# A change to a kernel

A Trainium2 kernel in Tile. Each change is traced through the code before it is run; then its result is given, and at the end why.

## The inputs

From the reference program:

~~~python
D_MODEL = 1024
BATCH = 1
SEQ = 256
DEPTH = 1
HEAD_DIM = 64
MOBA_HEADS = 8
MOBA_WIDTH = MOBA_HEADS * HEAD_DIM
MOBA_BLOCK = 256
MOBA_TOPK = 3
MOBA_Q_CHUNK = 16
DIFF_HEADS = 4
DIFF_QK_DIM = HEAD_DIM
DIFF_V_DIM = 2 * HEAD_DIM
DIFF_WIDTH = DIFF_HEADS * DIFF_V_DIM
MIX_WIDTH = MOBA_WIDTH + DIFF_WIDTH
IN_SPLITS = (MOBA_WIDTH, MOBA_WIDTH, MOBA_WIDTH,
             DIFF_HEADS * 2 * DIFF_QK_DIM, DIFF_HEADS * 2 * DIFF_QK_DIM, DIFF_WIDTH)
IN_COLS = sum(IN_SPLITS)
ATTN_Q_BLOCK = 128
ROPE_THETA = 10000.0
EPS = 1e-6
NEG_INF = -1e30
PEER_HEADS = 8
PEER_NKEYS = 128
PEER_EXPERTS = PEER_NKEYS * PEER_NKEYS
PEER_DK = 256
PEER_HALF = PEER_DK // 2
PEER_TOPK = 16
PEER_TOK_CHUNK = 128
kernel_name = "hymba_moba_diffattn_peer_layer"
_drawn_inputs = setup_inputs
def setup_inputs(seed: int = 0) -> dict:
    key = jax.random.key(seed)
    ks = jax.random.split(key, 20)
    f32 = jnp.float32
    def nrm(k, shape, scale):
        return jax.random.normal(k, shape, f32) * scale
    def gain(k, shape):
        return 1.0 + 0.01 * jax.random.normal(k, shape, f32)
    L = DEPTH
    return {
        "x": jax.random.normal(ks[0], (BATCH, SEQ, D_MODEL), f32),
        "attn_norm": gain(ks[1], (L, D_MODEL)),
        "w_in": nrm(ks[2], (L, D_MODEL, IN_COLS), D_MODEL ** -0.5),
        "q_norm_moba": gain(ks[3], (L, HEAD_DIM)),
        "k_norm_moba": gain(ks[4], (L, HEAD_DIM)),
        "q_norm_diff": gain(ks[5], (L, 2, DIFF_QK_DIM)),
        "k_norm_diff": gain(ks[6], (L, 2, DIFF_QK_DIM)),
        "lambda_q1": nrm(ks[7], (L, DIFF_QK_DIM), 0.1),
        "lambda_k1": nrm(ks[8], (L, DIFF_QK_DIM), 0.1),
        "lambda_q2": nrm(ks[9], (L, DIFF_QK_DIM), 0.1),
        "lambda_k2": nrm(ks[10], (L, DIFF_QK_DIM), 0.1),
        "moba_out_gain": gain(ks[11], (L, MOBA_HEADS, HEAD_DIM)),
        "diff_out_gain": gain(ks[12], (L, DIFF_HEADS, DIFF_V_DIM)),
        "w_out": nrm(ks[13], (L, MIX_WIDTH, D_MODEL), MIX_WIDTH ** -0.5),
        "ffn_norm": gain(ks[14], (L, D_MODEL)),
        "peer_query": nrm(ks[15], (L, D_MODEL, PEER_HEADS * PEER_DK), D_MODEL ** -0.5),
        "peer_sub_keys": nrm(ks[16], (L, PEER_HEADS, 2, PEER_NKEYS, PEER_HALF), PEER_HALF ** -0.5),
        "peer_down": nrm(ks[17], (L, PEER_EXPERTS, D_MODEL), D_MODEL ** -0.5),
        "peer_up": nrm(ks[18], (L, PEER_EXPERTS, D_MODEL), (PEER_HEADS * PEER_TOPK) ** -0.5),
    }
def setup_inputs(seed=0):
    import zlib
    import numpy as np
    out = dict(_drawn_inputs(seed))
    spreads = {}
    factors = {'attn_norm': 4.422,
     'q_norm_moba': 8.0,
     'k_norm_moba': 8.0,
     'q_norm_diff': 8.0,
     'k_norm_diff': 8.0,
     'lambda_k1': 29.152,
     'lambda_q2': 26.11,
     'lambda_k2': 38.515,
     'moba_out_gain': 50.525,
     'diff_out_gain': 64.0,
     'ffn_norm': 64.0,
     'lambda_q1': 8.0}
    for name, (base, spread) in spreads.items():
        noise = np.random.default_rng([zlib.crc32(name.encode()), seed]).standard_normal(out[name].shape)
        drawn = base * np.exp(spread * noise) if base else spread * noise
        out[name] = __import__('jax').numpy.asarray(drawn.astype(out[name].dtype))
    for name, factor in factors.items():
        out[name] = (out[name] * factor).astype(out[name].dtype)
    return out
~~~

## The kernel

This version passes the check below. Lines that stand in the diff are not repeated here, as marked.

~~~python
import math
from contextlib import ExitStack
import numpy as np
import concourse.bass as bass
import concourse.tile as tile
from concourse import mybir
from concourse._compat import with_exitstack
FT = mybir.dt.float32
BF = mybir.dt.bfloat16
I32 = mybir.dt.int32
U32 = mybir.dt.uint32
AF = mybir.ActivationFunctionType
OP = mybir.AluOpType
AX = mybir.AxisListType
PSUM = bass.MemoryType.PSUM
P = 128
T = 256
NT = 2
D = 1024
KC = D // P
HD = 64
EPS = 1e-6
NKEY = 128
TOPK = 16
PH = 8
# ... lines 26 to 47 stand in the diff
        hs = []
        for hf in range(2):
            w = wts.tile([P, KC // 2, 512], FT, name="w")
# ... lines 51 to 87 stand in the diff
        V.tensor_scalar(v, ssq, 1.0 / mean, EPS, op0=OP.mult, op1=OP.add)
        V.tensor_scalar(dst.bitcast(I32), v.bitcast(I32), 1, None, op0=OP.arith_shift_right)
        V.tensor_scalar(dst.bitcast(I32), dst.bitcast(I32), -1, 0x5F3759DF, op0=OP.mult, op1=OP.add)
        for _ in range(3):
            V.tensor_tensor(a, dst, v, op=OP.mult)
            V.scalar_tensor_tensor(a, a, -0.5, dst, op0=OP.mult, op1=OP.mult)
# ... lines 94 to 195 stand in the diff
                V.tensor_reduce(m, pss[par], axis=AX.X, op=OP.max)
                V.tensor_scalar(m, m, -scale, None, op0=OP.mult)
                for j in range(hb):
                    hd = b0 + 2 * j + par
                    S.activation(ex[:, hd], pss[par][:, j], AF.Exp, scale=scale, bias=mx[:, hd:hd + 1],
                                 accum_out=z[:, hd:hd + 1])
        rz = small.tile([P, 8], FT, name="rz")
        V.reciprocal(rz, z)
        if grp == DIFF:
            cf = small.tile([P, 4], FT, name="cf")
            rzv = rz.rearrange("p (h m) -> p h m", m=2)
            V.tensor_scalar(cf, rzv[:, :, 1], nlam, None, op0=OP.mult)
            for h in range(4):
# ... lines 209 to 234 stand in the diff
            S.copy(o, po)
            V.tensor_scalar(sq, o, 2.0 ** 67, -2.0 ** 67, op0=OP.min, op1=OP.max)
            S.activation(sq, sq, AF.Square, scale=2.0 ** -8)
            V.tensor_reduce(ss, sq, axis=AX.X, op=OP.add)
            fin = small.tile([P, nm], FT, name="fin")
            V.tensor_scalar(fin, ss, 2.0 ** 112, None, op0=OP.is_lt)
            V.tensor_scalar(ss, ss, 2.0 ** 112, None, op0=OP.min)
            rsqrt(rs, ss, nm, dv * 2.0 ** -16)
            V.tensor_tensor(rs, rs, fin, op=OP.mult)
        else:
            V.tensor_tensor(o, po, bc(rz, dv), op=OP.mult)
            S.activation(sq, o, AF.Square)
            V.tensor_reduce(ss, sq, axis=AX.X, op=OP.add)
            rsqrt(rs, ss, nm, dv)
        c0 = 512 * (1 - grp)
# ... lines 250 to 396 stand in the diff
    import concourse.bacc as bacc
    from concourse.bass_utils import run_bass_kernel_spmd
    f = lambda a: np.asarray(a)
    x2d = f(x)[0]
    order = [3, 4, 0, 1, 5, 2]
    win = f(w_in)[0].reshape(KC, P, 6, 512).transpose(2, 1, 0, 3)[order]
    wout = f(w_out)[0].reshape(KC, P, 2, 512).transpose(2, 1, 0, 3)
# ... lines 404 to 409 stand in the diff
    og = np.concatenate([f(moba_out_gain).reshape(-1), f(diff_out_gain).reshape(-1)])
    inv = 1.0 / (np.float32(10000.0) ** (np.arange(0, HD, 2, dtype=np.float32) / np.float32(HD)))
    ang = np.arange(T, dtype=np.float32)[:, None] * inv[None, :].astype(np.float32)
# ... lines 413 to 418 stand in the diff
        ("an", f(attn_norm)[0].reshape(KC, P).T),
        ("fn", f(ffn_norm)[0]),
        ("win", win),
        ("qkg", qkg),
        ("lam", lam),
        ("og", og),
        ("wout", wout),
# ... lines 426 to 432 stand in the diff
    for name, a in ins:
# ... lines 434 to 441 stand in the diff
~~~

## The check

Each version is built for the chip and then run in the instruction-level simulator with its race detector on. The run must end, and the outputs must be finite and agree with the reference within bounds. A version can fail by a data race, a semaphore race, a deadlock, NaN or inf, wrong values, a read of memory that it has not written, or a refusal by the build. The simulator fills memory that was never written with NaN and refuses most reads of bytes that still belong to an earlier tile. Tile gives a tile its slot at its first write; tiles of one tag take their slots in the order in which the code first writes them, while other ready work may be reordered; a deadlock over slots is found when the kernel is built.

## Change 1, to the kernel above

~~~diff
--- before.py
+++ after.py
@@ -26,22 +26,35 @@
 NSEL = PH * TOPK
 NEG = -1e30
 LAM0 = 0.8 - 0.6 * math.exp(-0.3 * 0)
-NPAIR = [16, 8, 5, 4, 3, 2, 2, 2] + [1] * 8
-NCAND = sum(NPAIR)
-SB = 2
+PAIRS = [(a, b) for a in range(TOPK) for b in range(TOPK) if (a + 1) * (b + 1) <= TOPK]
+NCAND = len(PAIRS)
+RUNS = ((0, 1, 0, 8), (1, 1, 0, 4), (2, 1, 0, 2), (3, 1, 0, 2), (4, 4, 0, 1),
+        (0, 1, 8, 8), (1, 1, 4, 4), (2, 1, 2, 3), (3, 1, 2, 2), (4, 1, 1, 2), (5, 3, 1, 1), (8, 8, 0, 1))
+NHALF = 20
+SEGS = ((0, 1, 16), (1, 1, 8), (2, 1, 5), (3, 1, 4), (4, 1, 3), (5, 1, 2), (6, 1, 2), (7, 1, 2), (8, 8, 1))
+GT = 104
+ST = T - GT
+T0D = P - GT
+RING = 5
+TRING = 4
+LAG = 16
+H_R, S_R, H_G, S_G = 2, 2, 1, 1
 @with_exitstack
 def hymba_peer_kernel(ctx, tc, xT_d, x_d, an_d, fn_d, win_d, qkg_d, lam_d, og_d, wout_d,
-                      wq_d, sk_d, uv_d, rope_d, out_d):
+                      wq_d, sk_d, uv_d, dn_d, rope_d, iop_d, outa_d, outb_d):
     nc = tc.nc
     V, S, G, PE = nc.vector, nc.scalar, nc.gpsimd, nc.tensor
+    ctx.enter_context(tc.manual_schedule())
+    left, right = ExitStack(), ExitStack()
     const = ctx.enter_context(tc.tile_pool(name="const", bufs=1))
     small = ctx.enter_context(tc.tile_pool(name="small", bufs=3))
-    work = ctx.enter_context(tc.tile_pool(name="work", bufs=2))
-    one = ctx.enter_context(tc.tile_pool(name="one", bufs=1))
-    wts = ctx.enter_context(tc.tile_pool(name="wts", bufs=4))
-    gat = ctx.enter_context(tc.tile_pool(name="gat", bufs=5))
-    psA = ctx.enter_context(tc.tile_pool(name="psA", bufs=4, space=PSUM))
-    psB = ctx.enter_context(tc.tile_pool(name="psB", bufs=4, space=PSUM))
+    psA = ctx.enter_context(tc.tile_pool(name="psA", bufs=5, space=PSUM))
+    psP = ExitStack()
+    psB = psP.enter_context(tc.tile_pool(name="psB", bufs=3, space=PSUM))
+    wts = left.enter_context(tc.tile_pool(name="wts", bufs=6))
+    rt1 = left.enter_context(tc.tile_pool(name="rt1", bufs=1))
+    att = right.enter_context(tc.tile_pool(name="att", bufs=1, side="right"))
+    aw = right.enter_context(tc.tile_pool(name="aw", bufs=2, side="right"))
     def bcast(dst, src, n):
         nc.scalar.dma_start(dst, bass.AP(tensor=src.tensor, offset=src.offset, ap=[[0, P], [1, n]]))
     def load_w(src):
@@ -51,37 +64,36 @@
             nc.sync.dma_start(w, src[:, hf * 4:hf * 4 + 4])
             hs.append(w)
         return lambda k: hs[k // 4][:, k % 4]
-    xT, x_sb = [], []
-    for tt in range(NT):
-        t = const.tile([P, KC, P], FT, name=f"xT{tt}")
-        xT.append(t)
-        t = const.tile([P, D], FT, name=f"x{tt}")
-        x_sb.append(t)
+    def ps():
+        return psA.tile([P, 512], FT, name="psA")
+    xT = [att.tile([P, KC, P], FT, name=f"xT{t}") for t in range(NT)]
+    x2 = [const.tile([P, D], FT, name=f"x{t}", tag=f"x{t}") for t in range(NT)]
+    an = att.tile([P, KC], FT, name="an")
     nc.scalar.dma_start(xT[0], xT_d[0])
-    an = const.tile([P, KC], FT, name="an")
     nc.scalar.dma_start(an, an_d)
-    nc.scalar.dma_start(x_sb[0], x_d[0:P])
-    rope = one.tile([P, NT, 2, HD], FT, name="rope")
+    nc.scalar.dma_start(x2[0], x_d[0:P])
+    nc.scalar.dma_start(xT[1], xT_d[1])
+    nc.scalar.dma_start(x2[1], x_d[P:])
+    rope = att.tile([P, NT, 2, HD], FT, name="rope")
     nc.scalar.dma_start(rope, rope_d)
-    qkg = one.tile([P, 2, 6, HD], FT, name="qkg")
+    qkg = att.tile([P, 2, 6, HD], FT, name="qkg")
     bcast(qkg, qkg_d, 2 * 6 * HD)
-    lamt = one.tile([P, 4, HD], FT, name="lamt")
+    lamt = att.tile([P, 4, HD], FT, name="lamt")
     bcast(lamt, lam_d, 4 * HD)
-    og = const.tile([P, D], FT, name="og")
+    og = att.tile([P, D], FT, name="og")
     bcast(og, og_d, D)
-    fn = const.tile([P, D], FT, name="fn")
+    fn = att.tile([P, D], FT, name="fn")
     bcast(fn, fn_d, D)
-    sk = const.tile([P, 2 * PH, NKEY], FT, name="sk")
-    ij = one.tile([P, P], I32, name="ij")
+    ij = att.tile([P, P], I32, name="ij")
     G.iota(ij, pattern=[[1, P]], base=0, channel_multiplier=-1)
     ident = const.tile([P, P], FT, name="ident")
     V.tensor_scalar(ident, ij, 0.0, None, op0=OP.is_equal)
-    identb = const.tile([P, P], BF, name="identb")
+    identb = att.tile([P, P], BF, name="identb")
     V.tensor_scalar(identb, ij, 0.0, None, op0=OP.is_equal)
-    maskb = const.tile([P, P], BF, name="maskb")
+    maskb = att.tile([P, P], BF, name="maskb")
     V.tensor_scalar(maskb, ij, 0.0, NEG, op0=OP.is_gt, op1=OP.mult)
-    iota50 = const.tile([P, NCAND], FT, name="iota50")
-    G.iota(iota50, pattern=[[1, NCAND]], base=0, channel_multiplier=0, allow_small_or_imprecise_dtypes=True)
+    iota = const.tile([P, NKEY], FT, name="iota")
+    G.iota(iota, pattern=[[1, NKEY]], base=0, channel_multiplier=0, allow_small_or_imprecise_dtypes=True)
     def rsqrt(dst, ssq, n, mean):
         v = small.tile([P, n], FT, name="rs_v")
         a = small.tile([P, n], FT, name="rs_a")
@@ -94,102 +106,100 @@
             V.scalar_tensor_tensor(dst, a, 1.5, dst, op0=OP.add, op1=OP.mult)
     def bc(t, n):
         return t[:, :, None].to_broadcast([P, t.shape[1], n])
+    r1 = []
+    for tt in range(NT):
+        junk = aw.tile([P, D], FT, name="junk", tag="ex")
+        ss = small.tile([P, 1], FT, name="ss1")
+        S.activation(junk, x2[tt], AF.Square, accum_out=ss)
+        r = att.tile([P, 1], FT, name=f"r1_{tt}")
+        V.tensor_tensor(xT[tt], xT[tt], bc(an, P), op=OP.mult)
+        rsqrt(r, ss, 1, D)
+        r1.append(r)
     ropeC, ropeS = [], []
     for tt in range(NT):
-        c = const.tile([P, 6, HD], FT, name=f"rC{tt}")
-        s = const.tile([P, 6, HD], FT, name=f"rS{tt}")
+        c = att.tile([P, 6, HD], FT, name=f"rC{tt}")
+        s = att.tile([P, 6, HD], FT, name=f"rS{tt}")
         G.tensor_tensor(c, qkg[:, 0], rope[:, tt, 0, None, :].to_broadcast([P, 6, HD]), op=OP.mult)
         G.tensor_tensor(s, qkg[:, 1], rope[:, tt, 1, None, :].to_broadcast([P, 6, HD]), op=OP.mult)
         ropeC.append(c)
         ropeS.append(s)
-    le = small.tile([P, 2], FT, name="le")
-    lj = one.tile([P, HD], FT, name="lj")
+    le = att.tile([P, 2], FT, name="le")
+    lj = att.tile([P, HD], FT, name="lj")
     for m in range(2):
         V.scalar_tensor_tensor(lj, lamt[:, 2 * m], 1.0, lamt[:, 2 * m + 1], op0=OP.mult, op1=OP.mult,
                                accum_out=le[:, m:m + 1])
     S.activation(le, le, AF.Exp)
-    nlam = const.tile([P, 1], FT, name="nlam")
+    nlam = att.tile([P, 1], FT, name="nlam")
     V.tensor_tensor(nlam, le[:, 1:2], le[:, 0:1], op=OP.subtract)
     V.tensor_scalar(nlam, nlam, -LAM0, None, op0=OP.add)
     V.tensor_scalar(og[:, 512:], og[:, 512:], 1.0 - LAM0, None, op0=OP.mult)
-    kTs, vals = {}, {}
     scale = HD ** -0.5
     DIFF, MOBA = 0, 1
-    def norm_in(tt):
-        if tt:
-            nc.scalar.dma_start(xT[tt], xT_d[tt])
-            nc.scalar.dma_start(x_sb[tt], x_d[tt * P:(tt + 1) * P])
-        junk = one.tile([P, D], FT, name="junk")
-        ss = small.tile([P, 1], FT, name="ss1")
-        S.activation(junk, x_sb[tt], AF.Square, accum_out=ss)
-        r = const.tile([P, 1], FT, name=f"r1_{tt}")
-        rsqrt(r, ss, 1, D)
-        V.tensor_tensor(xT[tt], xT[tt], bc(an, P), op=OP.mult)
-        return r
-    def proj(tt, ci, r1):
-        w = load_w(win_d[ci])
-        ps = psA.tile([P, 512], FT, name="psA")
+    GRP = {0: (2, 2), 1: (4, 2), 2: (0, 1), 3: (1, 1)}
+    W, qk, vals, pend, soft, outs, mixT = {}, {}, {}, {}, {}, {}, {}
+    def proj(ci, tt):
+        if tt == 0:
+            W[ci] = load_w(win_d[ci])
+        p = psB.tile([P, 512], FT, name="psB")
         for k in range(KC):
-            PE.matmul(ps, lhsT=xT[tt][:, k], rhs=w(k), start=(k == 0), stop=(k == KC - 1))
+            PE.matmul(p, lhsT=xT[tt][:, k], rhs=W[ci](k), start=(k == 0), stop=(k == KC - 1))
         if ci >= 4:
-            v = const.tile([P, 512], FT, name=f"v{ci}_{tt}")
-            S.activation(v, ps, AF.Copy, scale=r1)
+            v = att.tile([P, 512], FT, name=f"v{ci}_{tt}")
+            S.activation(v, p, AF.Copy, scale=r1[tt])
             vals[ci - 4, tt] = v
-            return None
-        pr = work.tile([P, 8, HD], FT, name="pr")
-        S.activation(pr.rearrange("p h d -> p (h d)"), ps, AF.Copy, scale=r1)
-        sq = work.tile([P, 8, HD], FT, name="sq")
-        S.activation(sq.rearrange("p h d -> p (h d)"), ps, AF.Square, scale=r1)
+            return
+        pr = aw.tile([P, 8, HD], FT, name="pr")
+        S.activation(pr.rearrange("p h d -> p (h d)"), p, AF.Copy, scale=r1[tt])
+        sq = aw.tile([P, 8, HD], FT, name="sq")
+        S.activation(sq.rearrange("p h d -> p (h d)"), p, AF.Square, scale=r1[tt])
         ss = small.tile([P, 8], FT, name="ssq")
         V.tensor_reduce(ss, sq, axis=AX.X, op=OP.add)
         rs = small.tile([P, 8], FT, name="rsq")
         rsqrt(rs, ss, 8, HD)
-        g0, n = ((2, 2), (4, 2), (0, 1), (1, 1))[ci]
-        prv = pr.rearrange("p (h m) d -> p h m d", m=n)
-        o = work.tile([P, 8, HD], FT, name="qo")
-        t = work.tile([P, 8, HD], FT, name="qt")
-        ov = o.rearrange("p (h m) d -> p h m d", m=n)
-        tv = t.rearrange("p (h m) d -> p h m d", m=n)
+        g0, n = GRP[ci]
         nh = 8 // n
+        o = aw.tile([P, 8, HD], FT, name="qo")
+        t = aw.tile([P, 8, HD], FT, name="qt")
+        prv, ov, tv = (a.rearrange("p (h m) d -> p h m d", m=n) for a in (pr, o, t))
         for m in range(n):
-            C, S_ = ropeC[tt], ropeS[tt]
-            V.tensor_tensor(ov[:, :, m], prv[:, :, m], C[:, None, g0 + m, :].to_broadcast([P, nh, HD]), op=OP.mult)
             for hf in range(2):
                 a = slice(hf * 32, hf * 32 + 32)
                 b = slice(32 - hf * 32, 64 - hf * 32)
                 G.tensor_tensor(tv[:, :, m, a], prv[:, :, m, b],
-                                S_[:, None, g0 + m, a].to_broadcast([P, nh, 32]), op=OP.mult)
-        V.tensor_tensor(o, o, t, op=OP.add)
+                                ropeS[tt][:, None, g0 + m, a].to_broadcast([P, nh, 32]), op=OP.mult)
+            V.tensor_tensor(ov[:, :, m], prv[:, :, m],
+                            ropeC[tt][:, None, g0 + m, :].to_broadcast([P, nh, HD]), op=OP.mult)
+        G.tensor_tensor(o, o, t, op=OP.add)
         V.tensor_tensor(o, o, bc(rs, HD), op=OP.mult)
-        pt = psA.tile([P, 4, P], FT, name="psA")
-        of = o.rearrange("p h d -> p (h d)")
+        pend[ci, tt] = o
+    def turn(ci, tt):
+        of = pend.pop((ci, tt)).rearrange("p h d -> p (h d)")
+        pt = ps().rearrange("p (a b) -> p a b", b=P)
         for b in range(4):
             PE.transpose(pt[:, b], of[:, b * P:(b + 1) * P], ident)
-        if ci % 2:
-            qk = const.tile([P, 4, P], FT, name=f"kT{ci}_{tt}")
-            kTs[ci // 2, tt] = qk
-        else:
-            qk = one.tile([P, 4, P], FT, name=f"qT{ci}")
-        S.copy(qk, pt)
-        return qk
-    def scores(tt, grp, qT):
+        q = att.tile([P, 4, P], FT, name=f"qk{ci}_{tt}")
+        S.copy(q, pt)
+        qk[ci, tt] = q
+    def scores(tt, grp):
+        cq = 2 * grp
+        qT = qk[cq, tt]
         nk = (tt + 1) * P
         hb = 512 // nk
-        ex = one.tile([P, 8, nk], FT, name="ex")
+        ex = aw.tile([P, 8, nk], FT, name="ex")
         mx = small.tile([P, 8], FT, name="mx")
         z = small.tile([P, 8], FT, name="z")
         for b0 in range(0, 8, 2 * hb):
-            pss = [psA.tile([P, hb, nk], FT, name="psA") for _ in range(2)]
+            pss = [ps().rearrange("p (a b) -> p a b", b=nk) for _ in range(2)]
             for j in range(hb):
                 for par in range(2):
                     hd = b0 + 2 * j + par
-                    ps = pss[par]
+                    p = pss[par]
                     rows = slice(64 * par, 64 * par + 64)
                     if tt:
-                        PE.matmul(ps[:, j, :P], lhsT=qT[rows, hd // 2], rhs=kTs[grp, 0][rows, hd // 2],
+                        PE.matmul(p[:, j, :P], lhsT=qT[rows, hd // 2], rhs=qk[cq + 1, 0][rows, hd // 2],
                                   start=True, stop=True)
-                    PE.matmul(ps[:, j, tt * P:], lhsT=identb, rhs=maskb, start=True, stop=False)
-                    PE.matmul(ps[:, j, tt * P:], lhsT=qT[rows, hd // 2], rhs=kTs[grp, tt][rows, hd // 2],
+                    PE.matmul(p[:, j, tt * P:], lhsT=identb, rhs=maskb, start=True, stop=False)
+                    PE.matmul(p[:, j, tt * P:], lhsT=qT[rows, hd // 2], rhs=qk[cq + 1, tt][rows, hd // 2],
                               start=False, stop=True)
             for par in range(2):
                 m = mx[:, b0 + par:b0 + 2 * hb:2]
@@ -209,26 +219,30 @@
                 V.tensor_scalar(ex[:, 2 * h], ex[:, 2 * h], rz[:, 2 * h:2 * h + 1], None, op0=OP.mult)
                 V.scalar_tensor_tensor(ex[:, 2 * h], ex[:, 2 * h + 1], cf[:, h:h + 1], ex[:, 2 * h],
                                        op0=OP.mult, op1=OP.add)
+        soft[tt, grp] = ex, rz
+    def probsT(tt, grp):
+        ex, rz = soft.pop((tt, grp))
         nm, step = (4, 2) if grp == DIFF else (8, 1)
         nb = tt + 1
         blocks = [(h, kb) for h in range(nm) for kb in range(nb)]
-        pT = one.tile([P, nm * nb, P], FT, name="pT")
+        pT = att.tile([P, nm * nb, P], FT, name="pT", tag="pT")
         for i0 in range(0, len(blocks), 4):
-            pt = psA.tile([P, 4, P], FT, name="psA")
+            pt = ps().rearrange("p (a b) -> p a b", b=P)
             for j, (h, kb) in enumerate(blocks[i0:i0 + 4]):
                 PE.transpose(pt[:, j], ex[:, h * step, kb * P:(kb + 1) * P], ident)
             S.copy(pT[:, i0:i0 + 4], pt)
-        return pT, rz
-    def attend(tt, grp, pT, rz):
+        soft[tt, grp] = pT, rz
+    def attend(tt, grp):
+        pT, rz = soft.pop((tt, grp))
         nm, dv = (4, 128) if grp == DIFF else (8, 64)
         nb = tt + 1
-        po = psA.tile([P, nm, dv], FT, name="psA")
+        po = ps().rearrange("p (a b) -> p a b", b=dv)
         for h in range(nm):
             for kb in range(nb):
                 PE.matmul(po[:, h], lhsT=pT[:, h * nb + kb],
                           rhs=vals[grp, kb][:, h * dv:(h + 1) * dv], start=(kb == 0), stop=(kb == nb - 1))
-        o = work.tile([P, nm, dv], FT, name="ao", tag="qo")
-        sq = work.tile([P, nm, dv], FT, name="sq")
+        o = aw.tile([P, nm, dv], FT, name="ao", tag="qo")
+        sq = aw.tile([P, nm, dv], FT, name="sq")
         ss = small.tile([P, nm], FT, name="ssq")
         rs = small.tile([P, nm], FT, name="rsq")
         if grp == DIFF:
@@ -250,147 +264,344 @@
         V.tensor_tensor(o, o, bc(rs, dv), op=OP.mult)
         of = o.rearrange("p h d -> p (h d)")
         V.tensor_tensor(of, of, og[:, c0:c0 + 512], op=OP.mult)
-        pt = psA.tile([P, 4, P], FT, name="psA")
+        outs[tt, grp] = of
+    def mixturn(tt, grp):
+        of = outs.pop((tt, grp))
+        pt = ps().rearrange("p (a b) -> p a b", b=P)
         for b in range(4):
             PE.transpose(pt[:, b], of[:, b * P:(b + 1) * P], ident)
-        mt = one.tile([P, 4, P], FT, name=f"mT{grp}")
+        mt = att.tile([P, 4, P], FT, name=f"mT{grp}_{tt}")
         S.copy(mt, pt)
-        return mt
-    def mix(tt, mtd, mtm):
-        x2t = x_sb[tt]
+        mixT[tt, grp] = mt
+    wops = {}
+    def wout(tt, grp):
         for n in range(2):
-            wo = load_w(wout_d[n])
-            ps = psA.tile([P, 512], FT, name="psA")
-            for i, k in enumerate((0, 1, 2, 3, 4, 5, 6, 7)):
-                PE.matmul(ps, lhsT=(mtm[:, k] if k < 4 else mtd[:, k - 4]), rhs=wo(k),
-                          start=(i == 0), stop=(i == KC - 1))
-            V.tensor_tensor(x2t[:, n * 512:(n + 1) * 512], ps, x2t[:, n * 512:(n + 1) * 512], op=OP.add)
-        junk = one.tile([P, D], FT, name="junk")
+            if (tt, grp) == (0, MOBA):
+                W["o", n] = load_w(wout_d[n])
+            if grp == MOBA:
+                wops[tt, n] = psB.tile([P, 512], FT, name="psB") if 2 * tt + n < 3 else ps()
+            for i in range(4):
+                k = i + 4 * (1 - grp)
+                PE.matmul(wops[tt, n], lhsT=mixT[tt, grp][:, i], rhs=W["o", n](k),
+                          start=(k == 0), stop=(k == KC - 1))
+    xn, xnT = {}, {}
+    xnTd = const.tile([P, KC, ST], FT, name="xnTd")
+    x2T = const.tile([P, KC, ST], FT, name="x2T")
+    def resid(tt):
+        for n in range(2):
+            c = slice(n * 512, (n + 1) * 512)
+            V.tensor_tensor(x2[tt][:, c], wops.pop((tt, n)), x2[tt][:, c], op=OP.add)
+        junk = aw.tile([P, D], FT, name="junk", tag="ex")
         ss = small.tile([P, 1], FT, name="ss1")
-        S.activation(junk, x2t, AF.Square, accum_out=ss)
+        S.activation(junk, x2[tt], AF.Square, accum_out=ss)
         r = small.tile([P, 1], FT, name="r2")
         rsqrt(r, ss, 1, D)
-        xt = const.tile([P, D], FT, name=f"xn{tt}")
-        V.scalar_tensor_tensor(xt, x2t, r, fn, op0=OP.mult, op1=OP.mult)
-        xnT = xT[tt]
+        xn[tt] = (const if tt == 0 else att).tile([P, D], FT, name=f"xn{tt}")
+        V.scalar_tensor_tensor(xn[tt], x2[tt], r, fn, op0=OP.mult, op1=OP.mult)
+    def turnx(tt):
+        if tt == 0:
+            dst = rt1.tile([P, KC, P], FT, name="xnT0")
+        else:
+            dst = xnTd[:, :, T0D:]
+        xnT[tt] = dst
         for c0 in range(0, KC, 4):
-            pt = psA.tile([P, 4, P], FT, name="psA")
+            pt = ps().rearrange("p (a b) -> p a b", b=P)
             for b in range(4):
-                PE.transpose(pt[:, b], xt[:, (c0 + b) * P:(c0 + b + 1) * P], ident)
-            S.copy(xnT[:, c0:c0 + 4], pt)
-        return xt, xnT
-    eid, gate = [], []
-    for tt in range(NT):
-        e = const.tile([P, NSEL], I32, name=f"eid{tt}")
-        g = const.tile([P, NSEL], FT, name=f"gate{tt}")
-        eid.append(e)
-        gate.append(g)
-    def route(tt, c4, xnT):
-        w = load_w(wq_d[c4])
-        sc = work.tile([P, 4, NKEY], FT, name="sc")
-        qs = work.tile([P, 4, P], FT, name="qs")
-        ps = psB.tile([P, 4, P], FT, name="psB")
+                PE.transpose(pt[:, b], xn[tt][:, (c0 + b) * P:(c0 + b + 1) * P], ident)
+            S.copy(dst[:, c0:c0 + 4], pt)
+            if tt == 0 and T0D:
+                V.tensor_copy(xnTd[:, c0:c0 + 4, :T0D], dst[:, c0:c0 + 4, GT:])
+    def turnx2(tt):
+        for c0 in range(0, KC, 4):
+            pt = ps().rearrange("p (a b) -> p a b", b=P)
+            for b in range(4):
+                PE.transpose(pt[:, b], x2[tt][:, (c0 + b) * P:(c0 + b + 1) * P], ident)
+            if tt:
+                S.copy(x2T[:, c0:c0 + 4, T0D:], pt)
+            else:
+                S.copy(x2T[:, c0:c0 + 4, :T0D], pt[:, :, GT:])
+    A, B = 0, 1
+    proj(2, A)
+    proj(2, B)
+    turn(2, A)
+    proj(3, A)
+    turn(2, B)
+    proj(3, B)
+    turn(3, A)
+    proj(5, A)
+    turn(3, B)
+    scores(A, MOBA)
+    proj(5, B)
+    probsT(A, MOBA)
+    scores(B, MOBA)
+    proj(0, A)
+    attend(A, MOBA)
+    probsT(B, MOBA)
+    proj(0, B)
+    turn(0, A)
+    attend(B, MOBA)
+    mixturn(A, MOBA)
+    proj(1, A)
+    turn(0, B)
+    mixturn(B, MOBA)
+    proj(1, B)
+    turn(1, A)
+    proj(4, A)
+    turn(1, B)
+    scores(A, DIFF)
+    proj(4, B)
+    scores(B, DIFF)
+    probsT(A, DIFF)
+    attend(A, DIFF)
+    wout(A, MOBA)
+    probsT(B, DIFF)
+    attend(B, DIFF)
+    wout(B, MOBA)
+    mixturn(A, DIFF)
+    wout(A, DIFF)
+    resid(A)
+    mixturn(B, DIFF)
+    wout(B, DIFF)
+    resid(B)
+    turnx(A)
+    turnx(B)
+    turnx2(B)
+    turnx2(A)
+    right.close()
+    psP.close()
+    right = ctx
+    gat = ctx.enter_context(tc.tile_pool(name="gat", bufs=RING, side="right"))
+    tab = ctx.enter_context(tc.tile_pool(name="tab", bufs=TRING, side="right"))
+    hp = ctx.enter_context(tc.tile_pool(name="hp", bufs=LAG + 2, side="right"))
+    wp = ctx.enter_context(tc.tile_pool(name="wp", bufs=3, side="right"))
+    ctx.enter_context(left)
+    rt = left.enter_context(tc.tile_pool(name="rt", bufs=2))
+    iop = rt1.tile([P, NCAND], FT, name="iop")
+    bcast(iop, iop_d, NCAND)
+    sk = rt1.tile([P, 2 * PH, NKEY], FT, name="sk")
+    nc.scalar.dma_start(sk, sk_d)
+    eid = const.tile([P, NSEL], I32, name="eid")
+    gate = [const.tile([P, NSEL], FT, name=f"gate{t}") for t in range(NT)]
+    ef = [const.tile([P, NSEL], FT, name=f"ef{t}") for t in range(NT)]
+    qs, scs, rs1 = {}, {}, {}
+    def query(tt, c4):
+        if tt == 0:
+            W["q", c4] = load_w(wq_d[c4])
+        w = W["q", c4]
+        q = rt.tile([P, 4, P], FT, name="qs")
+        p = ps().rearrange("p (a b) -> p a b", b=P)
         for c in range(4):
             for k in range(KC):
-                PE.matmul(ps[:, c], lhsT=w(k)[:, c * P:(c + 1) * P], rhs=xnT[:, k], start=(k == 0), stop=(k == KC - 1))
-        S.copy(qs, ps)
-        ps = psB.tile([P, 4, NKEY], FT, name="psB")
+                PE.matmul(p[:, c], lhsT=w(k)[:, c * P:(c + 1) * P], rhs=xnT[tt][:, k], start=(k == 0), stop=(k == KC - 1))
+        S.copy(q, p)
+        qs[tt, c4] = q
+    def keys(tt, c4):
+        sc = rt.tile([P, 4, NKEY], FT, name="sc")
+        p = ps().rearrange("p (a b) -> p a b", b=NKEY)
+        q = qs.pop((tt, c4))
         for c in range(4):
-            PE.matmul(ps[:, c], lhsT=qs[:, c], rhs=sk[:, c4 * 4 + c], start=True, stop=True)
-        S.copy(sc, ps)
-        ts_ = work.tile([P, 2, 2, TOPK], FT, name="tops")
-        ti = work.tile([P, 2, 2, TOPK], U32, name="topi")
+            PE.matmul(p[:, c], lhsT=q[:, c], rhs=sk[:, c4 * 4 + c], start=True, stop=True)
+        S.copy(sc, p)
+        scs[tt, c4] = sc
+    def sums(eng, dst, src, runs):
+        o = 0
+        for a0, na, b0, nb in runs:
+            d = dst[:, :, o:o + na * nb]
+            if na == 1:
+                eng.tensor_tensor(d, src[:, :, 1, b0:b0 + nb], src[:, :, 0, a0:a0 + 1].to_broadcast([P, 2, nb]), op=OP.add)
+            else:
+                eng.tensor_tensor(d, src[:, :, 0, a0:a0 + na], src[:, :, 1, b0:b0 + 1].to_broadcast([P, 2, na]), op=OP.add)
+            o += na * nb
+    def route1(tt, c4):
+        sc = scs.pop((tt, c4))
+        ts_ = rt.tile([P, 2, 2, TOPK], FT, name="tops")
+        ti = rt.tile([P, 2, 2, TOPK], U32, name="topi")
         for h in range(2):
             for m in range(2):
                 s_ = sc[:, 2 * h + m]
                 V.max(ts_[:, h, m, :8], s_)
                 V.max_index(ti[:, h, m, :8], ts_[:, h, m, :8], s_)
-                s2 = work.tile([P, NKEY], FT, name="s2")
+                s2 = rt.tile([P, NKEY], FT, name="s2")
                 V.match_replace(s2, ts_[:, h, m, :8], s_, -3.0e38)
                 V.max(ts_[:, h, m, 8:], s2)
                 V.max_index(ti[:, h, m, 8:], ts_[:, h, m, 8:], s2)
-        tf = work.tile([P, 2, 2, TOPK], FT, name="tf")
+        tf = rt.tile([P, 2, 2, TOPK], FT, name="tf")
         V.tensor_copy(tf, ti)
         V.tensor_scalar(tf[:, :, 0], tf[:, :, 0], float(NKEY), None, op0=OP.mult)
-        cs = work.tile([P, 2, NCAND], FT, name="cs")
-        ci = work.tile([P, 2, NCAND], FT, name="ci")
-        for dst, src in ((cs, ts_), (ci, tf)):
-            o = 0
-            for a0, na, nb in ((0, 1, 16), (1, 1, 8), (2, 1, 5), (3, 1, 4), (4, 1, 3), (5, 1, 2), (6, 1, 2),
-                               (7, 1, 2), (8, 8, 1)):
-                d = dst[:, :, o:o + na * nb]
-                if na == 1:
-                    V.tensor_tensor(d, src[:, :, 1, :nb], src[:, :, 0, a0:a0 + 1].to_broadcast([P, 2, nb]), op=OP.add)
-                else:
-                    V.tensor_tensor(d, src[:, :, 0, a0:a0 + na], src[:, :, 1, 0:1].to_broadcast([P, 2, na]), op=OP.add)
-                o += na * nb
-        best = work.tile([P, 2, TOPK], FT, name="best")
-        pos = work.tile([P, 2, TOPK], U32, name="pos")
+        cs = rt.tile([P, 2, NCAND], FT, name="cs")
+        ci = rt.tile([P, 2, NCAND], FT, name="ci")
+        sums(G, ci, tf, RUNS)
+        sums(V, cs, ts_, [(a0, na, 0, nb) for a0, na, nb in SEGS])
+        best = rt.tile([P, 2, TOPK], FT, name="best")
+        pos = rt.tile([P, 2, TOPK], U32, name="pos")
         for h in range(2):
             V.max(best[:, h, :8], cs[:, h])
             V.max_index(pos[:, h, :8], best[:, h, :8], cs[:, h])
-            s3 = work.tile([P, NCAND], FT, name="s3")
+            s3 = rt.tile([P, NCAND], FT, name="s3")
             V.match_replace(s3, best[:, h, :8], cs[:, h], -3.0e38)
             V.max(best[:, h, 8:], s3)
             V.max_index(pos[:, h, 8:], best[:, h, 8:], s3)
-        posf = work.tile([P, 2, TOPK], FT, name="posf")
+        posf = rt.tile([P, 2, TOPK], FT, name="posf")
         V.tensor_copy(posf, pos)
-        ef = work.tile([P, 2, TOPK], FT, name="ef")
-        s4 = work.tile([P, NCAND], FT, name="s4")
+        hits = []
+        for k0, n in ((0, NHALF), (8, NCAND)):
+            e = rt.tile([P, 2, 8, n], FT, name=f"hit{k0}")
+            V.tensor_tensor(e, iop[:, None, None, :n].to_broadcast([P, 2, 8, n]),
+                            posf[:, :, k0:k0 + 8, None].to_broadcast([P, 2, 8, n]), op=OP.is_equal)
+            for h in range(2):
+                G.tensor_tensor(e[:, h], e[:, h], ci[:, h, None, :n].to_broadcast([P, 8, n]), op=OP.mult)
+            hits.append(e)
         c0 = c4 * 2 * TOPK
-        for h in range(2):
-            for k in range(TOPK):
-                V.scalar_tensor_tensor(s4, iota50, posf[:, h, k:k + 1], ci[:, h], op0=OP.is_equal, op1=OP.mult,
-                                       accum_out=ef[:, h, k:k + 1])
-            V.tensor_copy(eid[tt][:, c0 + h * TOPK:c0 + (h + 1) * TOPK], ef[:, h])
         g = gate[tt][:, c0:c0 + 2 * TOPK].rearrange("p (h k) -> p h k", h=2)
         V.tensor_tensor(g, best, best[:, :, 0:1].to_broadcast([P, 2, TOPK]), op=OP.subtract)
         S.activation(g, g, AF.Exp)
+        rs1[tt, c4] = hits, g
+    def route2(tt, c4):
+        hits, g = rs1.pop((tt, c4))
+        c0 = c4 * 2 * TOPK
+        fv = ef[tt][:, c0:c0 + 2 * TOPK].rearrange("p (h k) -> p h k", h=2)
+        for i, e in enumerate(hits):
+            V.tensor_reduce(fv[:, :, 8 * i:8 * i + 8], e, axis=AX.X, op=OP.add)
+        if tt == 0:
+            V.tensor_copy(eid[:, c0:c0 + 2 * TOPK], ef[tt][:, c0:c0 + 2 * TOPK])
         gz = small.tile([P, 2], FT, name="gz")
         V.tensor_reduce(gz, g, axis=AX.X, op=OP.add)
         V.reciprocal(gz, gz)
         V.tensor_tensor(g, g, bc(gz, TOPK), op=OP.mult)
-    def experts(tt, k0, k1, xt):
-        for k0 in range(k0, k1, SB):
-            uvs = []
-            hd_ = small.tile([P, SB], FT, name="hdot")
-            for j in range(SB):
-                uv = gat.tile([P, 2 * D], FT, name="uv")
-                uvs.append(uv)
-                G.indirect_dma_start(out=uv, out_offset=None, in_=uv_d,
-                                     in_offset=bass.IndirectOffsetOnAxis(ap=eid[tt][:, k0 + j:k0 + j + 1], axis=0))
-                V.scalar_tensor_tensor(uv[:, :D], uv[:, :D], 1.0, xt, op0=OP.mult, op1=OP.mult,
-                                       accum_out=hd_[:, j:j + 1])
-            wv = small.tile([P, SB], FT, name="wv")
-            S.activation(wv, hd_, AF.Gelu)
-            V.tensor_tensor(wv, wv, gate[tt][:, k0:k0 + SB], op=OP.mult)
-            for j in range(SB):
-                V.scalar_tensor_tensor(x_sb[tt], uvs[j][:, D:], wv[:, j:j + 1], x_sb[tt], op0=OP.mult, op1=OP.add)
-    def front(tt):
-        r1 = norm_in(tt)
-        mq = proj(tt, 2, r1)
-        mk = proj(tt, 3, r1)
-        pm = scores(tt, MOBA, mq)
-        dq = proj(tt, 0, r1)
-        proj(tt, 5, r1)
-        mtm = attend(tt, MOBA, *pm)
-        proj(tt, 1, r1)
-        pd = scores(tt, DIFF, dq)
-        proj(tt, 4, r1)
-        mtd = attend(tt, DIFF, *pd)
-        if tt == 0:
-            nc.sync.dma_start(sk, sk_d)
-        return mix(tt, mtd, mtm)
-    xt0, xnT0 = front(0)
-    for c4 in range(4):
-        route(0, c4, xnT0)
-        experts(0, c4 * 32, c4 * 32 + 32, xt0)
-    nc.sync.dma_start(out_d[0:P], x_sb[0])
-    xt1, xnT1 = front(1)
-    for c4 in range(4):
-        route(1, c4, xnT1)
-        experts(1, c4 * 32, c4 * 32 + 32, xt1)
-    nc.sync.dma_start(out_d[P:], x_sb[1])
+    accP = const.tile([P, D], FT, name="accP", tag="x1")
+    rows, dots = {}, {}
+    def issue(k):
+        if k < NSEL:
+            rows[k] = gat.tile([P, 2 * D], FT, name="uv")
+            G.indirect_dma_start(out=rows[k][:GT], out_offset=None, in_=uv_d,
+                                 in_offset=bass.IndirectOffsetOnAxis(ap=eid[:GT, k:k + 1], axis=0))
+    def finish(k):
+        uv, h = rows.pop(k), dots.pop(k)
+        w = small.tile([P, 1], FT, name="wv")
+        V.tensor_tensor(w[:GT], h[:GT], gate[0][:GT, k:k + 1], op=OP.mult)
+        if k % 2 == 0:
+            V.scalar_tensor_tensor(x2[0][:GT], uv[:GT, D:], w[:GT], x2[0][:GT], op0=OP.mult, op1=OP.add)
+        elif k == 1:
+            S.activation(accP[:GT], uv[:GT, D:], AF.Copy, scale=w[:GT])
+        else:
+            S.activation(uv[:GT, D:], uv[:GT, D:], AF.Copy, scale=w[:GT])
+            G.tensor_tensor(accP[:GT], accP[:GT], uv[:GT, D:], op=OP.add)
+        issue(k + RING)
+    def slots():
+        for k in range(RING):
+            issue(k)
+        for k in range(NSEL):
+            if k:
+                finish(k - 1)
+            h = small.tile([P, 1], FT, name="hdot")
+            V.scalar_tensor_tensor(rows[k][:GT, :D], rows[k][:GT, :D], 1.0, xn[0][:GT], op0=OP.mult, op1=OP.mult,
+                                   accum_out=h[:GT])
+            S.activation(h[:GT], h[:GT], AF.Gelu)
+            dots[k] = h
+            yield k
+        finish(NSEL - 1)
+        V.tensor_tensor(x2[0][:GT], x2[0][:GT], accP[:GT], op=OP.add)
+        nc.scalar.dma_start(outa_d, x2[0][:GT])
+        while True:
+            yield NSEL
+    slot = slots()
+    done = [0]
+    def gather(n):
+        for _ in range(n):
+            next(slot)
+            done[0] += 1
+    hid, nh = {}, [0]
+    def hidden(n):
+        for _ in range(n):
+            j = nh[0]
+            if j >= NKEY:
+                return
+            nh[0] += 1
+            w = tab.tile([P, KC, P], FT, name="dn")
+            nc.sync.dma_start(w, dn_d[j])
+            p = ps()
+            for k in range(KC):
+                PE.matmul(p[:, :ST], lhsT=w[:, k], rhs=xnTd[:, k], start=(k == 0), stop=(k == KC - 1))
+            h = hp.tile([P, ST], FT, name="h")
+            S.activation(h, p[:, :ST], AF.Gelu)
+            hid[j] = h
+    order = [(tt, c4) for c4 in range(4) for tt in range(NT)]
+    query(*order[0])
+    for n, o in enumerate(order):
+        if n + 1 < len(order):
+            query(*order[n + 1])
+        keys(*o)
+        route1(*o)
+        if n == 0:
+            route2(*o)
+        elif n > 1:
+            route2(*order[n - 1])
+        hidden(H_R)
+        if n:
+            gather(S_R)
+    route2(*order[-1])
+    left.close()
+    gp = ctx.enter_context(tc.tile_pool(name="gp", bufs=1))
+    oh = ctx.enter_context(tc.tile_pool(name="oh", bufs=2))
+    lists = []
+    for tt in (1, 0):
+        ei = gp.tile([P, NSEL], I32, name="ei")
+        li = gp.tile([P, 2, NSEL], I32, name="li")
+        lf = gp.tile([P, 2, NSEL], FT, name="lf")
+        V.tensor_copy(ei, ef[tt])
+        V.tensor_scalar(li[:, 0], ei, 7, None, op0=OP.arith_shift_right)
+        V.tensor_scalar(li[:, 1], ei, 127, None, op0=OP.bitwise_and)
+        V.tensor_copy(lf, li)
+        lt = const.tile([P, 3, P], FT, name=f"lt{tt}")
+        p = ps().rearrange("p (a b) -> p a b", b=P)
+        for m in range(3):
+            PE.transpose(p[:, m], lf[:, m] if m < 2 else gate[tt], ident)
+        S.copy(lt, p[:, :3])
+        lists.append(lt)
+    psO = ctx.enter_context(tc.tile_pool(name="psO", bufs=1, space=PSUM))
+    Gt = gp.tile([P, NKEY, ST], FT, name="Gt")
+    cols = [(0, T0D + t, t) for t in range(P)] + [(1, t, GT + t) for t in range(T0D)]
+    for q in range(0, ST, 4):
+        a = oh.tile([P, 4, NKEY], FT, name="oa")
+        b = oh.tile([P, 4, NKEY], FT, name="ob")
+        l, c0, t0 = cols[q]
+        V.tensor_tensor(a, iota[:, None, :].to_broadcast([P, 4, NKEY]),
+                        lists[l][:, 0, t0:t0 + 4, None].to_broadcast([P, 4, NKEY]), op=OP.is_equal)
+        p = ps().rearrange("p (a b) -> p a b", b=NKEY)
+        for i in range(4):
+            V.tensor_scalar(b[:, i], iota, lists[l][:, 1, t0 + i:t0 + i + 1], lists[l][:, 2, t0 + i:t0 + i + 1],
+                            op0=OP.is_equal, op1=OP.mult)
+            PE.matmul(p[:, i], lhsT=a[:, i], rhs=b[:, i], start=True, stop=True)
+        S.copy(Gt[:, :, c0:c0 + 4].rearrange("p j t -> p t j"), p)
+        if q % 16 == 12:
+            hidden(H_G)
+        if q % 8 == 4:
+            gather(S_G)
+    acc = [psO.tile([P, 512], FT, name=f"acc{b}") for b in range(3)]
+    wq_ = {}
+    def weigh(j):
+        if j < NKEY:
+            w = wp.tile([P, ST], FT, name="w")
+            V.tensor_tensor(w, hid.pop(j), Gt[:, j], op=OP.mult)
+            wq_[j] = w
+    s0 = done[0]
+    weigh(0)
+    weigh(1)
+    for j in range(NKEY):
+        hidden(1)
+        u = tab.tile([P, D], FT, name="up")
+        nc.sync.dma_start(u, uv_d.rearrange("(i j) d -> j i d", j=NKEY)[j, :, D:])
+        w = wq_.pop(j)
+        for c in range(KC):
+            PE.matmul(acc[c // 3][:, (c % 3) * ST:(c % 3 + 1) * ST], lhsT=u[:, c * P:(c + 1) * P], rhs=w,
+                      start=(j == 0 and c % 3 == 0), stop=(j == NKEY - 1))
+        weigh(j + 2)
+        gather((j + 1) * (NSEL + 1 - s0) // NKEY + s0 - done[0])
+    for b in range(3):
+        n = min(3, KC - 3 * b)
+        o = x2T[:, 3 * b:3 * b + n]
+        V.tensor_tensor(o, acc[b][:, :n * ST].rearrange("p (c t) -> p c t", t=ST), o, op=OP.add)
+        nc.sync.dma_start(outb_d[:, 3 * b:3 * b + n], o)
 def kernel(x, attn_norm, w_in, q_norm_moba, k_norm_moba, q_norm_diff, k_norm_diff,
            lambda_q1, lambda_k1, lambda_q2, lambda_k2, moba_out_gain, diff_out_gain,
            w_out, ffn_norm, peer_query, peer_sub_keys, peer_down, peer_up):
@@ -404,6 +615,7 @@
     wq = f(peer_query)[0].reshape(KC, P, 4, 512).transpose(2, 1, 0, 3)
     sk = f(peer_sub_keys)[0].reshape(2 * PH, NKEY, 128).transpose(2, 0, 1)
     uv = np.concatenate([f(peer_down)[0], f(peer_up)[0]], axis=1)
+    dn = f(peer_down)[0].reshape(NKEY, NKEY, KC, P).transpose(1, 3, 2, 0)
     qkg = np.concatenate([f(q_norm_moba), f(k_norm_moba), f(q_norm_diff)[0], f(k_norm_diff)[0]], axis=0)
     qkg = np.stack([qkg, np.concatenate([qkg[:, 32:], qkg[:, :32]], axis=1)])
     lam = np.concatenate([f(lambda_q1), f(lambda_k1), f(lambda_q2), f(lambda_k2)], axis=0)
@@ -413,6 +625,9 @@
     cos, sin = np.cos(ang).astype(np.float32), np.sin(ang).astype(np.float32)
     rope = np.stack([np.concatenate([cos, cos], 1), np.concatenate([-sin, sin], 1)], axis=1)
     rope = rope.reshape(NT, P, 2, HD).transpose(1, 0, 2, 3)
+    flat = {p: i for i, p in enumerate(PAIRS)}
+    iop = np.array([flat[a, b] for a0, na, b0, nb in RUNS for a in range(a0, a0 + na) for b in range(b0, b0 + nb)],
+                   np.float32)
     ins = [
         ("xT", x2d.T.reshape(KC, P, NT, P).transpose(2, 1, 0, 3)),
         ("x", x2d),
@@ -426,7 +641,9 @@
         ("wq", wq),
         ("sk", sk),
         ("uv", uv),
+        ("dn", dn),
         ("rope", rope),
+        ("iop", iop),
     ]
     nc = bacc.Bacc("TRN2", target_bir_lowering=False, num_devices=1)
     arrays, args = {}, []
@@ -434,8 +651,10 @@
         a = np.ascontiguousarray(a)
         arrays[f"in_{name}_dram"] = a
         args.append(nc.dram_tensor(f"in_{name}_dram", a.shape, mybir.dt.from_np(a.dtype), kind="ExternalInput").ap())
-    args.append(nc.dram_tensor("out_0_dram", (T, D), FT, kind="ExternalOutput").ap())
+    args.append(nc.dram_tensor("out_0_dram", (GT, D), FT, kind="ExternalOutput").ap())
+    args.append(nc.dram_tensor("out_1_dram", (P, KC, ST), FT, kind="ExternalOutput").ap())
     with tile.TileContext(nc) as tc:
         hymba_peer_kernel(tc, *args)
     r = run_bass_kernel_spmd(nc, [arrays], core_ids=[0])
-    return r.results[0]["out_0_dram"].reshape(1, T, D)
+    top, rest = r.results[0]["out_0_dram"], r.results[0]["out_1_dram"]
+    return np.concatenate([top, rest.transpose(2, 1, 0).reshape(ST, D)], axis=0).reshape(1, T, D)
~~~

### Trace

1. Hunks in order.
- Constants: `PAIRS`, `RUNS`, `NHALF = 20`, `GT = 104`, `ST = 152`, `T0D = 24`, `RING = 5`, `TRING = 4`, `LAG = 16`. Pools: `psA` 5, `psB` 3, `wts` 6, `att`/`aw` on the right, `tc.manual_schedule()`.
- Loads: both token tiles up front, `ps()` helper, `iota` over 128.
- Attention split into `proj`, `turn`, `scores`; tags `ex`, `qo`, `psB`.
- `probsT`, `attend`: tag `pT`, `ao` on tag `qo`.
- `mixturn`, `wout`, `resid`, `turnx`, the call list; routing through `iop` and `hit0`/`hit8`; gathers for 104 tokens; a dense path for 152 tokens with `hid`, `Gt`, `acc`; `accP` on tag `x1`.
- Host: `dn`, `iop`, two outputs.

2. PSUM banks. Before `psP.close()` 5 + 3 = 8; afterwards `psA` 5 + `psO` three tags = 8. `wops` holds three `psB` tiles, (A,0), (A,1), (B,0), and one `psA` tile, (B,1). While that one is held, `mixturn` takes tiles freed by `S.copy`. `resid` frees all four, so both counts fit.

3. Tag `ex`, 2 slots. Order: two `junk`, ex(A,MOBA), ex(B,MOBA), ex(A,DIFF), ex(B,DIFF), two `junk`. Each ex is last read in `probsT`, which precedes the write two places on. Tag `qo`: q(0,B) is written, `turn(0, A)` frees q(0,A), `attend(B, MOBA)` takes it; `turn(0, B)` and `mixturn(B, MOBA)` free both before q(1,B). Never more than two are live.

4. `wts`, 6 slots, two per load. W[2], W[3], W[5] fill six; W[0] needs W[2], last read in `proj(2, B)`. W["o",0] and W["o",1] follow W[4], whose readers are earlier. Routing: order is (0,0),(1,0),(0,1),(1,1)…; W["q",3] is loaded at n=5 and needs W["q",0], last read at n=0. Every release precedes its request.

5. Does `hp` (18 slots) overflow? Routing calls `hidden(2)` eight times: 16. The G loop has q = 0…148, and `q % 16 == 12` holds at 12, 28, …, 140: nine calls, 25 in all. The first reader of any `hid` is `weigh(0)`, after that loop. The count is therefore set against the slots in step 6.

6. h tiles 0…17 take the 18 slots: sixteen from routing, then q=12 gives h16 and q=28 gives h17. At q=44 `S.activation(h, p[:, :ST], AF.Gelu)` writes h18 and needs the slot of h0. h0 is released only by `V.tensor_tensor(w, hid.pop(j), Gt[:, j], op=OP.mult)` with j=0. That instruction reads `Gt[:, 0]`, all 152 columns, written by `S.copy(Gt[:, :, c0:c0 + 4]...)` of every q up to 148.

7. Is this a cycle? The copies for q=48…148 follow the h18 activation on ScalarE in code order. The Trainium skill, "PSUM — Partial Sum Buffer", states that the ScalarE queue is strict FIFO. If the emitted order is the code order, h18 waits for `weigh(0)`, which waits for copies queued behind h18. What `tc.manual_schedule()` does is not stated, so the reordering case is tested as well.

8. With reordering. The copies have tag `Gt` and could pass h18. Each stalled `hidden` holds its `p = ps()`, tag `psA`, until its Gelu runs. Tiles of one tag are first written in code order. The stalled calls are at q=44, 60, 76, 92, 108, 124, 140: h18…h24, seven `psA` tiles. After q=108 five are held, h18…h22, which is all of `psA`. The `p` of q=112 is written later in code than those five, so it has no slot. Its matmuls cannot run, `Gt` columns 136 onward are never written, `weigh(0)` never runs, and h0 is never released. Delaying a hidden matmul does not help, because later `psA` tiles cannot be written before it. The cycle stands on every schedule.

9. Could a pool slot count differ from 18? `tc.tile_pool(name="hp", bufs=LAG + 2` with `LAG = 16` gives 18, and all tiles are `name="h"`, one tag. The reordered case would need 25 − 4 = 21 slots at the least. The shortfall is real.

10. SBUF, since a refusal for space could come first. Per partition in KiB, `const`: x0 4, x1 4, ident 0.5, iota 0.5, xnTd 4.75, x2T 4.75, xn0 4, eid/gate/ef 2.5, lt 3, total 28. `wts` 48. `att`: xT 8, rope 1, qkg 3, lamt 1, og 4, fn 4, ij and masks 1, rC/rS 6, v 8, qk 16, pT 8, mT 8, xn1 4, small items under 1, about 73. `aw`: ex 16, four 2 KiB tags 16, 32. `rt1`: 4 + 8 + 0.2. The attention phase is about 194 with `small`, under the ≈208 usable in the Trainium skill, "SBUF — State Buffer". Routing: 28 + 48 + 12 + gat 40 + tab 32 + hp 10.7 + wp 1.8 + rt about 22 gives about 195. Last phase: 28 + 84.5 + Gt 76 + 2.5 + oh 8 gives about 200. None exceeds the limit.

11. Operands. `G.tensor_tensor` touches only SBUF tiles. `resid` and the final add each have one PSUM input. `acc` slices span 3 × 152 = 456 columns, within a bank; `start` is set once per bank and the groups use disjoint columns, the idiom that stays correct. The `[:GT]` operands start at partition 0.

12. Tag `x1`. `accP` is first written at `finish(1)`; x2[1] is last read in `turnx2(B)`, earlier. `xnTd[:, :, :24]` comes from `turnx(A)`, the rest from `turnx(B)`, both before `hidden`.

13. Gather timing. Gathers start at n=1; `issue(0..4)` reads `eid` columns 0…4, written by `route2` at n=0. Fourteen slots run in routing, the furthest issue being 17, under 32. `hit0` has 2 slots: route1 at n=1 and n=2 are live, `route2(order[1])` frees one before n=3. No fault arises here.

14. `RUNS` sums to 8+4+2+2+4 = 20, then 8+4+3+2+2+3+8 = 30, 50 = `NCAND`. The first 20 are the pairs with product at most 8, which hold the top eight, and `iop` maps into the `SEGS` order. Values look consistent.

15. Weighing. Banks, space, operands and indices close. The `hp` count does not: 25 h tiles are written before the first is read, against 18 slots, and `psA` cannot absorb the surplus. This is certain on every schedule and is found at build, before any run-time fault. A refusal over pool stacking or the manual schedule is possible but nothing printed shows one. The forecast is a deadlock over slots.

Verdict before the run: it deadlocks (chance of passing: 3 in 100).

### Result

The version deadlocked.

~~~text
DeadlockException: Deadlock detected!
Tile h_2862 (needed by I-2863, InstActivation from kernel.py::526) is waiting for a slot of tag 'h' (without tag= or offset=, a tile's tag is its name) of pool 'hp' (bufs=18); all of that tag's slots are held by h_1360, h_1373, h_1510, h_1523, h_1695, h_1708, h_1872, h_1885, h_2045, h_2058, h_2223, h_2236, h_2396, h_2409, h_2535, h_2548, h_2690, h_2776.
Tile dn_3281 (needed by I-3282, InstDMACopy from kernel.py::521) is waiting for a slot of tag 'dn' (without tag= or offset=, a tile's tag is its name) of pool 'tab' (bufs=4); all of that tag's slots are held by dn_2937, dn_3023, dn_3109, dn_3195.
If the tiles on a line above must be live at the same time, raise bufs= for their tag or give some of them another tag.
  line 656, in kernel: with tile.TileContext(nc) as tc:
~~~

## Trying a fix

Steps 5 and 6 found it. `h_2862` is the nineteenth `h`; the eighteen holders of `hp` (`bufs=18`) are h0 to h17. Step 7's ScalarE order stalls `Gt`; the four held `dn` tiles, with `dn_3281` waiting, follow. The repair must stop `hidden` at `LAG + 2` before `weigh(0)`.

~~~diff
--- before.py
+++ after.py
@@ -575,5 +575,5 @@
         S.copy(Gt[:, :, c0:c0 + 4].rearrange("p j t -> p t j"), p)
         if q % 16 == 12:
-            hidden(H_G)
+            hidden(min(H_G, LAG + 2 - nh[0]))
         if q % 8 == 4:
             gather(S_G)
~~~

Routing writes 16 `h` tiles and q=12 and q=28 two more; later calls get zero or less and do nothing. `weigh(0)` and `weigh(1)` then free h0 and h1. At iteration j, `hidden(1)` writes h(18+j) into the slot of h(j), already weighed. No space is added. All 128 tiles are still made. The remaining risk is a fault in the last phase that the deadlock hid. Chance of passing: 77 in 100.

The patched version stopped with an error in the simulator.

~~~text
RuntimeError: I-7279: start=False matmul into acc0_3336 outside an open accumulation group in that PSUM bank (none started, already stopped, or the data belongs to another group): missing start=True?
~~~

### A second try, on top of the first

The slot deadlock is gone, and a fault that it hid shows. The message names `I-7279`, a `start=False` matmul into `acc0_3336`. In `acc[c // 3]`, three chunks share one bank, and `start` is set only at j=0 for `c % 3 == 0`, so one group serves all three. But `stop=(j == NKEY - 1)` is set on every chunk. At j=127, c=0 closes the group, and c=1 then writes with no group open: "already stopped". Counting the numbers from `acc0_3336`, at the spacing of the earlier messages, puts c=1 of j=127 at 7279; c=1 of j=0 would come thousands earlier. The change's `stop` is at fault. It must fall on each bank's last chunk: c=2, c=5 and c=7. The same line serves all three banks.

~~~diff
--- before.py
+++ after.py
@@ -595,5 +595,5 @@
         for c in range(KC):
             PE.matmul(acc[c // 3][:, (c % 3) * ST:(c % 3 + 1) * ST], lhsT=u[:, c * P:(c + 1) * P], rhs=w,
-                      start=(j == 0 and c % 3 == 0), stop=(j == NKEY - 1))
+                      start=(j == 0 and c % 3 == 0), stop=(j == NKEY - 1 and (c % 3 == 2 or c == KC - 1)))
         weigh(j + 2)
         gather((j + 1) * (NSEL + 1 - s0) // NKEY + s0 - done[0])
~~~

Each bank now opens once, at j=0 with c=0, 3 or 6, and closes once, at j=127 with c=2, 5 or 7, so no `start=False` matmul falls outside a group. The reads of `acc` come after the close. Slots, space and arithmetic stay as they were. The run had already reached the last iteration of the loop; what remains is the final adds, the two stores and the comparison of values, where an index slip could still show. Chance of passing: 86 in 100.

The patched version passed the check.

The run confirms that the two edits together pass; no chip ran the patched version. The cap cures the deadlock and gives up seven of the nine `hidden` calls of the `Gt` loop. "must stop" is too strong: 25 slots for `hp` would also break the cycle, for about 4.2 KiB more, which no run tried. The `stop` edit only satisfies the check.

## Why change 1 failed

The rule, from the messages and the code: a slot returns only after its tile's last use, and a write that finds no slot waits for one. The wait becomes a deadlock when the last use of every tile that holds one of the tag's slots needs the waiting write, or work queued behind it. Before the change the kernel had no `h` tiles and no `hp` pool.

The second fault's rule is the simulator's: for the `acc` matmuls here, the first `stop=True` closes the accumulation group of its bank, whichever columns it names. On trn2 the Trainium skill, "PSUM — Partial Sum Buffer", gives `last_mm` no observable effect, so the sums there do not depend on that flag.

On a chip. The build stops while the instructions are being ordered, so no program exists and nothing reaches a chip.

The trace in hindsight. Steps 5 to 7 decided the deadlock.

Step 3 is false on tag `qo`: it leaves out the `ao` of `attend(A, MOBA)`, held until `mixturn(A, MOBA)`, so q(0,B) is the third tile and must wait for `turn(0, A)`; no cycle forms, because those transposes do not depend on the waiting write. The `ao` of `attend(B, MOBA)` therefore does not take the slot of q(0,A), as the step says, but waits for `mixturn(A, MOBA)`.

Step 8 argued a reordered case that was not run. The message has no line for tag `psA`, and the waiting `dn` tile, which the step missed, fits engines stalled in code order better. Step 9's 21 and step 15's "certain on every schedule" rest on that case.

Step 11 checked `start` on the `acc` banks but not `stop`, and so missed the second fault; step 15's "Banks, space, operands and indices close" is therefore false for the check. The runs show no refusal over space or pool stacking.

To carry over. When a change lets a producer run ahead into a pool whose first reader comes after a later loop, count every tile of that tag written before that first reader, over all call sites, and compare with `bufs`; if there are more, ask whether that reader can run while the surplus write waits. Where several chunks share one accumulation group in a bank, check `stop` as well as `start`: the simulator wants it on the last chunk alone.
